# A change to a kernel

A Trainium2 kernel in Tile. Each change is traced through the code before it is run; then its result is given, and at the end why.

## The inputs

From the reference program:

~~~python
D_MODEL = 2048
BATCH = 1
SEQ = 256
DEPTH = 2
GRID_W = 64
POOL_WINDOWS = (2, 4, 8, 16)
POOL_GROUPS = 4
POOL_GROUP_W = D_MODEL // 16
POOL_W = POOL_GROUPS * POOL_GROUP_W
ATT_HEAD_DIM = 128
ATT_HEADS = (D_MODEL - POOL_W) // ATT_HEAD_DIM
ATT_KV_HEADS = 4
ATT_GROUP = ATT_HEADS // ATT_KV_HEADS
Q_W = ATT_HEADS * ATT_HEAD_DIM
KV_W = ATT_KV_HEADS * ATT_HEAD_DIM
Q_BLOCK = 128
ROPE_THETA = 10000.0
AB_IN_W = POOL_W + Q_W + 2 * KV_W
AB_OUT_W = POOL_W + Q_W
MLSTM_HEADS = 8
MLSTM_HEAD_DIM = D_MODEL // MLSTM_HEADS
MLSTM_W = MLSTM_HEADS * MLSTM_HEAD_DIM
MLSTM_CHUNK = 64
C_IN_W = 4 * MLSTM_W + 4 * MLSTM_HEADS
FORGET_BIAS = 3.0
D_FF = 5632
CONV_WIDTH = 3
NORM_EPS = 1e-6
kernel_name = "hybrid_pool_gqa_mlstm_convffn_encoder"
_drawn_inputs = setup_inputs
def setup_inputs(seed: int = 0) -> dict:
    key = jax.random.key(seed)
    ks = jax.random.split(key, 20)
    n_even = (DEPTH + 1) // 2
    n_odd = DEPTH // 2
    f32 = jnp.float32
    def dense(k, shape, fan_in):
        return jax.random.normal(k, shape, f32) * (fan_in ** -0.5)
    def gain(k, shape):
        return 1.0 + 0.02 * jax.random.normal(k, shape, f32)
    x = jax.random.normal(ks[0], (BATCH, SEQ, D_MODEL), f32)
    norm_mix = gain(ks[1], (DEPTH, D_MODEL))
    norm_ffn = gain(ks[2], (DEPTH, D_MODEL))
    w_in_ab = dense(ks[3], (n_even, D_MODEL, AB_IN_W), D_MODEL)
    pool_w = dense(ks[4], (n_even, POOL_GROUPS, POOL_GROUP_W, POOL_GROUP_W), POOL_GROUP_W)
    pool_scale = gain(ks[5], (n_even, POOL_W))
    q_norm = gain(ks[6], (n_even, ATT_HEAD_DIM))
    k_norm = gain(ks[7], (n_even, ATT_HEAD_DIM))
    w_out_ab = dense(ks[8], (n_even, AB_OUT_W, D_MODEL), AB_OUT_W)
    w_in_c = dense(ks[9], (n_odd, D_MODEL, C_IN_W), D_MODEL)
    gate_base = jnp.array([0.0, FORGET_BIAS, 0.0, FORGET_BIAS], f32)[None, :, None]
    b_gate_c = (gate_base + 0.1 * jax.random.normal(ks[10], (n_odd, 4, MLSTM_HEADS), f32)).reshape(
        n_odd, 4 * MLSTM_HEADS
    )
    h_norm_c = gain(ks[11], (n_odd, MLSTM_W))
    w_out_c = dense(ks[12], (n_odd, MLSTM_W, D_MODEL), MLSTM_W)
    w_up = dense(ks[13], (DEPTH, D_MODEL, 2 * D_FF), D_MODEL)
    conv_w = dense(ks[14], (DEPTH, CONV_WIDTH, 2 * D_FF), CONV_WIDTH)
    conv_b = 0.02 * jax.random.normal(ks[15], (DEPTH, 2 * D_FF), f32)
    w_down = dense(ks[16], (DEPTH, D_FF, D_MODEL), D_FF)
    return {
        "x": x,
        "norm_mix": norm_mix,
        "norm_ffn": norm_ffn,
        "w_in_ab": w_in_ab,
        "pool_w": pool_w,
        "pool_scale": pool_scale,
        "q_norm": q_norm,
        "k_norm": k_norm,
        "w_out_ab": w_out_ab,
        "w_in_c": w_in_c,
        "b_gate_c": b_gate_c,
        "h_norm_c": h_norm_c,
        "w_out_c": w_out_c,
        "w_up": w_up,
        "conv_w": conv_w,
        "conv_b": conv_b,
        "w_down": w_down,
    }
def setup_inputs(seed=0):
    import zlib
    import numpy as np
    out = dict(_drawn_inputs(seed))
    spreads = {}
    factors = {'pool_scale': 4.151,
     'q_norm': 8.0,
     'k_norm': 8.0,
     'h_norm_c': 23.05,
     'norm_ffn': 3.138,
     'conv_b': 3.208}
    for name, (base, spread) in spreads.items():
        noise = np.random.default_rng([zlib.crc32(name.encode()), seed]).standard_normal(out[name].shape)
        drawn = base * np.exp(spread * noise) if base else spread * noise
        out[name] = jnp.asarray(drawn.astype(out[name].dtype))
    for name, factor in factors.items():
        out[name] = (out[name] * factor).astype(out[name].dtype)
    return out
~~~

## The kernel

This version passes the check below. Parts that the changes do not touch are left out, as marked.

~~~python
from contextlib import ExitStack
import numpy as np
import concourse.bass as bass
import concourse.tile as tile
from concourse import mybir
from concourse._compat import with_exitstack
F32 = mybir.dt.float32
F32R = mybir.dt.float32r
AF = mybir.ActivationFunctionType
ALU = mybir.AluOpType
AX = mybir.AxisListType
PSUM = bass.MemoryType.PSUM
P = 128
D = 2048
S = 256
KT = D // P
# ... lines 17 to 25 left out
MD = 256
DFF = 5632
FT = DFF // P
FCH = [4, 8, 8, 8, 8, 8]
CH = 8
NEG = -1.0e30
NGATE = 96 + 8
WARM = 5
ATT_PARTS = [[4 + h for h in range(8)], [0, 1, 2, 3], [4 + h for h in range(8, 12)]]
ML_PARTS = [list(range(12)), list(range(12, 16))]
NG = 4 * KT
NB = D // 512
C_ID = 0
C_ONE = C_ID + P
C_CONV = C_ONE + P
C_PSC = C_CONV + 2 * 88 * 4
C_HN = C_PSC + 4
NC_ALL = C_HN + 16
A_QN = 0
A_COS = A_QN + 512
A_PW = A_COS + 512
A_INV = A_PW + 512
NC_ATT = A_INV + 1024
M_MSK = 0
M_BG = M_MSK + 512
NC_ML = M_BG + 1
class Stream:
    def __init__(self, nc, wpool, spool, srcs, load_ahead, split_ahead):
        self.nc, self.wpool, self.spool, self.srcs = nc, wpool, spool, srcs
# ... lines 55 to 73 stand in the diff
            then and then(c // n)
        self.hl[i] = hl
        self.n_split += 1
    def ahead(self, i, split=None):
        n = len(self.srcs)
        while self.n_load < min(n, i + self.la + 1):
            if self.n_load >= self.n_split + self.la - self.sa + 1:
                self.split()
            self.load()
        while self.n_split < min(n, i + (self.sa if split is None else split) + 1):
            self.split()
    def next(self):
        i = self.at
        self.ahead(i)
        self.at += 1
        return self.hl.pop(i)
class Weave:
    def __init__(self):
        self.t, self.q = 0.0, []
        self.free = {"pr": 2, "pt": 2, "qt": 2}
    def add(self, gen, delay=0.0):
        self.q.append([self.t + delay, gen])
    def wait(self, ready):
        while not ready():
            yield None
    def take(self, tag):
        yield from self.wait(lambda: self.free[tag])
        self.free[tag] -= 1
    def _run(self, e):
        try:
            d = next(e[1])
# ... lines 105 to 108 left out
        return d is not None
    def tick(self, dt):
        self.t += dt
        for e in list(self.q):
            if e[0] <= self.t and self._run(e):
                break
    def until(self, done):
        while not done():
            ran = False
            for e in sorted(self.q, key=lambda e: e[0]):
                self.t = max(self.t, e[0])
                ran = self._run(e)
                if ran:
                    break
            assert ran, "no task can run"
@with_exitstack
def trunk(ctx: ExitStack, tc: tile.TileContext, gx, xT, xn, call, catt, cml, weights, out):
# ... lines 126 to 131 left out
    actp = pool("act", 1)
# ... lines 133 to 137 left out
    mmp = pool("mm", 2, space=PSUM)
    psp = pool("ps", 4, space=PSUM)
    cst = cp.tile([P, NC_ALL], F32, tag="call", name="cst")
    gcol = cp.tile([P, NG], F32, tag="gcol", name="gcol")
    a_x = actp.tile([P, KT, S], F32, tag="B1", name="xT")
    x = xp.tile([P, 2, D], F32, tag="x", name="x")
    st = Stream(nc, wp, sp, weights, 5, 2)
    gx0 = actp.tile([P, NG + 2 * S], F32, tag="B0", name="gx0")
    ctx.enter_context(tc.manual_schedule(engines={mybir.EngineType.PE}))
    first = ExitStack()
    first.enter_context(tc.manual_schedule(engines={
# ... lines 149 to 151 left out
    st.load(2)
    st.load(2)
    for i in range(2, 8):
        nc.sync.dma_start(a_x[:, 2 * i : 2 * i + 2, :], xT[:, 2 * i - 2 : 2 * i, :])
        st.n_load < 5 and st.load()
    wv = Weave()
    ident = cst[:, C_ID : C_ID + P]
    ones = cst[:, C_ONE : C_ONE + P]
    def gain(n, k):
        c = n * KT + k
        return gcol[:, c : c + 1]
    def mm(out_, lhsT, rhs, start, stop):
        pe.matmul(out_, lhsT, rhs, start=start, stop=stop, skip_group_check=True)
    def rsqrt(ss, n, scale, name):
        t = smp.tile([P, n], F32, tag=f"rv{n}", name=f"rv_{name}")
        v.tensor_scalar(t, ss, scale, EPS, ALU.mult, ALU.add)
# ... lines 168 to 172 left out
        v.tensor_scalar(e, e, -0.5, 1.5, ALU.mult, ALU.add)
# ... lines 174 to 179 left out
    wps = psp.tile([P, 512], F32, tag="ps", name="wps")
    wact = smp.tile([P, 8], F32, tag="qss", name="wact")
    a.activation(wact, mhalf, AF.Copy)
    for i in range(WARM):
        pe.matmul(wps[:, :256], warm[:, :P], warm, start=True, stop=True, skip_group_check=True)
    class Norm:
        def __init__(self, n):
            self.n = n
            self.xx = actp.tile([P, KT, 2, S], F32R, tag="A", name=f"xx{n}")
            self.ss = smp.tile([P, 2, NB], F32, tag="nss", name=f"nss{n}")
            self.blocks, self.R, self.rcol = 0, None, None
        def at(self, k):
            wv.until(lambda: self.blocks > k // 4)
            return self.xx[:, k]
        def add(self, b):
            self.squares(b)
            wv.add(self.block(b), 3.0)
        def block(self, b):
            for k in (4 * b, 4 * b + 2):
                tr = psp.tile([P, 2, S], F32, tag="ps", name=f"xt{self.n}_{k}")
                for j in range(2):
                    for t in range(2):
                        c = (k + j) * P
                        pe.transpose(tr[:, j, t * P : t * P + P], x[:, t, c : c + P], ident)
# ... lines 204 to 221 left out
        def finish(self):
            n = self.n
            yield from wv.wait(lambda: self.blocks == NB)
            s2 = smp.tile([P, 2], F32, tag="nsum", name=f"nsum{n}")
            v.tensor_reduce(s2, self.ss, AX.X, ALU.add)
            self.rcol = rsqrt(s2, 2, 1.0 / D, f"n{n}")
            yield 2.5
            if n % 2 == 0:
                rr = dram.tile([2, P], F32, tag="rr", name=f"rr{n}")
                g.dma_start(rr.rearrange("t p -> p t"), self.rcol)
                R = sm1.tile([P, S], F32, tag="R", name=f"R{n}")
                g.dma_start(R.rearrange("p (t q) -> p t q", t=2), rr.unsqueeze(0).to_broadcast([P, 2, P]))
                self.R = R
                return
            dg = sm1.tile([P, 2, P], F32, tag="dg", name=f"dg{n}")
            for t in range(2):
                v.tensor_scalar_mul(dg[:, t, :], ident, self.rcol[:, t : t + 1])
            yield 1.0
            pr = psp.tile([P, 512], F32, tag="ps", name=f"npr{n}")
            mm(pr[:, 0:S], ones, dg.rearrange("p a b -> p (a b)"), True, True)
            R = sm1.tile([P, S], F32, tag="R", name=f"R{n}")
            v.tensor_copy(R, pr[:, 0:S])
            self.R = R
    def stat_group(act, kts, name):
        ps = mmp.tile([P, 2, 2, S], F32, tag="mm", name=name)
        stat_part(ps, act, kts, True, True)
        return ps
    def stat_part(ps, act, kts, first, last):
        n = len(kts)
        hl = None
        for i, k in enumerate(kts):
            if i % 4 == 0:
                hl = st.next()
            src = act(k)
            c = (i % 4) * 2 * P
            for m in range(2):
                mm(ps[:, m].rearrange("p a b -> p (a b)"), hl[:, 0, c + m * P : c + m * P + P],
                   src.rearrange("p a b -> p (a b)"), first and i == 0, False)
            for m in range(2):
                mm(ps[:, m, 1, :], hl[:, 1, c + m * P : c + m * P + P], src[:, 0, :], False,
                   last and i == n - 1)
            wv.tick(0.645)
    def mov_part(ps, act, kts, first, last):
        n = len(kts)
        hl = None
        for i, k in enumerate(kts):
            if i % 2 == 0:
                hl = st.next()
            src, c = act(k), i % 2 * 512
            wh, wl = hl[:, 0, c : c + 512], hl[:, 1, c : c + 512]
            for t in range(2):
                xh, xl = (src[:, j, t * P : t * P + P] for j in range(2))
                mm(ps[:, t], xh, wh, first and i == 0, False)
                mm(ps[:, t], xh, wl, False, False)
                mm(ps[:, t], xl, wh, False, last and i == n - 1)
            wv.tick(1.29)
    def mov_group(act, name, width=512, before=None, after=None):
        ps = mmp.tile([P, 2, 512 if width > 256 else width], F32, tag="mm", name=name)
        per = CH * P // width
        hl = None
        for k in range(KT):
            if k % per == 0:
                before and before(k)
                hl = st.next()
                after and after(k)
            src = act(k)
# ... lines 288 to 291 left out
            for t, i, j in terms:
                first, last = k == 0 and (width > 256 or t == 0), k == KT - 1 and (width > 256 or t == 1)
# ... lines 294 to 297 left out
    def gather(tp, ps, name):
        tb = tp.tile([P, 2, S], F32, tag="tb", name=f"tb_{name}")
        a.copy(tb, ps[:, :, 1, :])
        v.tensor_add(tb, ps[:, :, 0, :], tb)
        return tb
    def bc(ap, n):
        return ap.unsqueeze(1).to_broadcast([ap.shape[0], n, ap.shape[1]])
    def residual(ps, b, eng=None):
        for t in range(2):
            xs = x[:, t, b * 512 : b * 512 + 512]
            v.tensor_add(xs, xs, ps[:, t])
    def out_proj(cat, norm, name, parts, ready):
        pss = [mmp.tile([P, 2, 512], F32, tag="mm", name=f"op{name}_{i}") for i in range(2)]
        for i, kts in enumerate(parts):
# ... lines 312 to 316 left out
                ps = mmp.tile([P, 2, 512], F32, tag="mm", name=f"op{name}_{b}")
# ... lines 318 to 322 left out
    def attention_layer(norm, nxt):
        with ExitStack() as es:
            def lp(name, bufs):
                return es.enter_context(tc.tile_pool(name=name, bufs=bufs, reuse_waits="tile"))
            kp, tp, t1p = lp("att_c", 1), lp("att_t", 2), lp("att_1", 1)
# ... lines 328 to 331 left out
            def block(ps, ti, dst, name):
# ... lines 333 to 351 left out
                def scales():
                    s3 = ss.rearrange("p (t h) -> p t h", t=2)
# ... lines 354 to 361 left out
                if name == "k":
                    yield from wv.wait(lambda: norm.blocks == NB)
# ... lines 364 to 371 left out
                for h2 in range(2):
                    if name != "k":
                        yield from wv.take("qt")
                    tr = psp.tile([P, 2, S], F32, tag="ps", name=f"tr_{name}{h2}")
# ... lines 376 to 388 left out
            def head(h, qt, hh, kt, vt, rq):
                yield from wv.take("pr")
                kv = h // GROUP
                sc = psp.tile([P, 2, S], F32, tag="ps", name=f"sc{h}")
# ... lines 393 to 415 left out
                tr = psp.tile([P, 2, S], F32, tag="ps", name=f"ptr{h}")
# ... lines 417 to 423 left out
                yield from wv.wait(lambda: "v" in done)
                wv.free["pt"] += 1
                ov = psp.tile([P, 2, S], F32, tag="ps", name=f"ov{h}")
# ... lines 427 to 436 left out
            def xx(k):
# ... lines 438 to 453 left out
            def tables(k):
# ... lines 455 to 459 left out
                if k == 14:
                    for i in range(4):
                        gn = kc[:, A_QN + i * P : A_QN + (i + 1) * P]
                        tr = kc[:, A_COS + (i % 2) * 2 * P : A_COS + (i % 2 + 1) * 2 * P]
# ... lines 464 to 469 left out
            def q_block(ps, qb, gap):
                yield from wv.wait(lambda: qb == 0 or f"q{qb - 1}" in done)
                qt = []
                def dst(i):
                    qt.append(tp.tile([P, 2, 2, S], F32R, tag="qt", name=f"qt{qb}{i}"))
# ... lines 475 to 482 left out
            def pool_group(ps, g2):
# ... lines 484 to 514 left out
                py = psp.tile([P, 2, S], F32, tag="ps", name=f"py{g2}")
                for j in range(2):
                    mm(py[:, j, :], pw[:, 2 * g2 + j, :], pad[:, j, :S], True, True)
                for j in range(2):
                    c = cat(2 * g2 + j)
                    scale = cst[:, C_PSC + 2 * g2 + j : C_PSC + 2 * g2 + j + 1]
# ... lines 521 to 526 left out
            srcs = [(j, gx0[:, NG + j * S : NG + j * S + S], gx0[:, j : j + 1]) for j in range(2)]
# ... lines 528 to 562 left out
    def mlstm_layer(norm, nxt):
        with ExitStack() as es:
            def lp(name, bufs):
                return es.enter_context(tc.tile_pool(name=name, bufs=bufs, reuse_waits="tile"))
            kp, tp, t1p = lp("ml_c", 1), lp("ml_t", 2), lp("ml_1", 1)
# ... lines 568 to 572 left out
            def xx(k):
# ... lines 574 to 577 left out
            def gates(ps):
# ... lines 579 to 585 left out
                tr = psp.tile([P, S], F32, tag="ps", name="gtr")[:NGATE]
# ... lines 587 to 591 left out
                rb = t1p.tile([40, 4, S], F32, tag="at", name="rows_b")
                la, le, ll, B, gg, M, E, on = (r[:, j, :] for r in (ra, rb) for j in range(4))
# ... lines 594 to 613 left out
                cols = psp.tile([P, 2, 2, 40], F32, tag="ps", name="cols")
# ... lines 615 to 625 left out
            def scaled(ps, name, scale):
                u = gather(tp, ps, name)
                v.scalar_tensor_tensor(u, u, scale, bc(norm.R, 2), ALU.mult, ALU.mult)
                r = tp.tile([P, 2, 2, S], F32R, tag=name[0] + "hl", name=f"hl_{name}")
                a.copy(r[:, 0], u)
# ... lines 631 to 636 left out
            up = kc[:, M_MSK + 2 * P : M_MSK + 3 * P]
            masks = [low, upz, zlow, up]
            def head(h, q, kk, vt, hh):
                yield from wv.wait(lambda: gate)
# ... lines 641 to 646 left out
                for (t, d, c, n, o), mk in zip(blocks, masks):
                    v.scalar_tensor_tensor(arg[:, o : o + n], G[:, d, c : c + n], mc[:, 0, h, t, d : d + 1],
                                           mk, ALU.subtract, ALU.min)
                a.activation(arg, arg, AF.Exp)
                yield 5.5
                qk = psp.tile([P, 2, S], F32, tag="ps", name=f"qk{h}")
                for t in range(2):
                    for e in range(2):
                        q_h, q_l = (q[:, i, e, t * P : t * P + P] for i in range(2))
                        mm(qk[:, t, :], q_h, kk[:, 0, e, :], t == 0 and e == 0, False)
                        mm(qk[:, t, :], q_h, kk[:, 1, e, :], False, False)
                        mm(qk[:, t, :], q_l, kk[:, 0, e, :], False, t == 1 and e == 1)
                den = smp.tile([P, 4], F32, tag="den", name=f"den{h}")
                for i, (t, d, c, n, o) in enumerate(blocks):
                    v.scalar_tensor_tensor(arg[:, o : o + n], qk[:, t, c : c + n], 1.0, arg[:, o : o + n],
                                           ALU.mult, ALU.mult, accum_out=den[:, i : i + 1])
                r = smp.tile([P, 4], F32, tag="denr", name=f"denr{h}")
                v.scalar_tensor_tensor(r, den, -1.0, den, ALU.mult, ALU.max)
                v.tensor_max(r, r, mc[:, 1, h].rearrange("p t d -> p (t d)"))
                v.reciprocal(r, r)
                A = t1p.tile([P, 2, S], F32, tag="Amat", name=f"A{h}")
                v.tensor_scalar_mul(A[:, 0, :], arg[:, P : 3 * P], r[:, 1:2])
                v.scalar_tensor_tensor(A[:, 0, 0:P], arg[:, 0:P], r[:, 0:1], A[:, 0, 0:P], ALU.mult, ALU.add)
                v.tensor_scalar_mul(A[:, 1, :], arg[:, 3 * P : 5 * P], r[:, 2:3])
                v.scalar_tensor_tensor(A[:, 1, P:S], arg[:, 5 * P : 6 * P], r[:, 3:4], A[:, 1, P:S],
                                       ALU.mult, ALU.add)
                yield 5.0
                tr = psp.tile([P, 2, S], F32, tag="ps", name=f"atr{h}")
                for s_ in range(2):
                    for t in range(2):
                        pe.transpose(tr[:, s_, t * P : t * P + P], A[:, t, s_ * P : s_ * P + P], ident)
                at = t1p.tile([P, 2, 2, S], F32R, tag="at", name=f"at{h}")
                a.copy(at[:, 0], tr)
                v.tensor_sub(at[:, 1], tr, at[:, 0].bitcast(F32))
                yield 3.2
                av = psp.tile([P, 2, MD], F32, tag="ps", name=f"av{h}")
                for t in range(2):
                    for s_ in range(2):
                        a_h, a_l = (at[:, i, s_, t * P : t * P + P] for i in range(2))
                        vh, vl = (vt[:, i, s_, hh * MD : hh * MD + MD] for i in range(2))
                        mm(av[:, t, :], a_h, vh, t == 0 and s_ == 0, False)
                        mm(av[:, t, :], a_h, vl, False, False)
                        mm(av[:, t, :], a_l, vh, False, t == 1 and s_ == 1)
                ss = smp.tile([P, 2], F32, tag="hss", name=f"hss{h}")
                hn = tp.tile([P, 2, MD], F32, tag="hn", name=f"hn{h}")
# ... lines 692 to 694 left out
                for t in range(2):
                    a.activation(hn[:, t, :], av[:, t, :], AF.Copy, scale=r[:, t : t + 1])
                hns[h] = hn
            def gated(ps, heads):
                og = t1p.tile([P, 2, len(heads) * MD], F32, tag="og", name=f"og{heads[0]}")
                for t in range(2):
                    a.activation(og[:, t, :], ps[:, t, :], AF.Exp, scale=nrcol[:, t : t + 1])
                yield 1.2
                for i, h in enumerate(heads):
                    o = og[:, :, i * MD : i * MD + MD]
                    v.tensor_scalar_add(o, o, 1.0)
                    for t in range(2):
                        tc.keep_in_program_order(v.reciprocal(o[:, t], o[:, t]))
                        yield 2.5
                    yield from wv.wait(lambda: h in hns)
                    hn = hns[h]
                    tc.keep_in_program_order(v.tensor_mul(hn, hn, o))
                    yield 4.5
                    tr = psp.tile([P, 2, S], F32, tag="ps", name=f"htr{h}")
                    for e in range(2):
                        for t in range(2):
                            pe.transpose(tr[:, e, t * P : t * P + P], hn[:, t, e * P : e * P + P], ident)
                    for e in range(2):
                        c = cat(2 * h + e)
                        gn = cst[:, C_HN + 2 * h + e : C_HN + 2 * h + e + 1]
                        a.activation(c[:, 0, :], tr[:, e, :], AF.Copy, scale=gn)
                        v.scalar_tensor_tensor(c[:, 1, :], tr[:, e, :], gn, c[:, 0, :].bitcast(F32),
                                               ALU.mult, ALU.subtract)
                    done.add(h)
            hns, done = {}, set()
            wv.add(norm.finish(), 6.0)
            for hp in range(MH // 2):
                vf = t1p.tile([P, 2, 512], F32, tag="vf", name=f"mvf{hp}")
                for c, n in ((0, MD + 32), (MD, MD)) if hp == 0 else ((0, 512),):
                    ps = mov_group(xx, f"mv{hp}_{c}", n)
                    if hp + c == 0:
                        wv.until(lambda: norm.rcol is not None)
                        wv.add(gates(ps))
                    n = min(n, 512 if hp else MD)
                    for t in range(2):
                        a.activation(vf[:, t, c : c + n], ps[:, t, :n], AF.Copy, scale=norm.rcol[:, t : t + 1])
                vt = t1p.tile([P, 2, 2, 512], F32R, tag="vt", name=f"mvt{hp}")
                a.copy(vt[:, 0], vf)
                v.tensor_sub(vt[:, 1], vf, vt[:, 0].bitcast(F32))
                if hp == 0:
                    nrcol = kp.tile([P, 2], F32, tag="nrcol", name="nrcol")
                    v.tensor_scalar_mul(nrcol, norm.rcol, -1.0)
                for hh in range(2):
                    h = 2 * hp + hh
                    q = scaled(stat_group(xx, list(range(KT)), f"mq{h}"), f"q{h}", MD ** -0.5)
                    kk = scaled(stat_group(xx, list(range(KT)), f"mk{h}"), f"k{h}", 1.0)
                    wv.add(head(h, q, kk, vt, hh))
                wv.add(gated(mov_group(xx, f"mo{hp}"), [2 * hp, 2 * hp + 1]))
            def ready(i):
                wv.until(lambda: set(range(6 + 2 * i)) <= done)
            out_proj(cat, nxt, "1", ML_PARTS, ready)
    def ffn_layer(layer, norm, nxt):
        with ExitStack() as es:
# ... lines 753 to 768 stand in the diff
                    a.activation(y[:, j, :], u[:, j, :], AF.Identity, scale=cw(tl, 1), bias=cw(tl, 3))
                    v.scalar_tensor_tensor(y[:, j, 1:S], u[:, j, 0 : S - 1], cw(tl, 0), y[:, j, 1:S],
# ... lines 771 to 781 stand in the diff
                n = len(kts)
                def terms(i, k, hl):
                    t, c0, c1 = parts[i]
                    ps = pss[i][:, : c1 - c0]
                    wh, wl = (hl[:, j, k % 2 * 512 + c0 : k % 2 * 512 + c1] for j in range(2))
                    xh, xl = (gt[:, k, j, t * P : t * P + P] for j in range(2))
                    mm(ps, xh, wh, k == kts[0], False)
                    mm(ps, xh, wl, False, False)
                    mm(ps, xl, wh, False, k == kts[-1])
                for k in kts[:-2]:
                    if k % 2 == 0:
                        hl = st.next()
                    for i in range(2):
                        terms(i, k, hl)
                hl = st.next()
                for i, (t, c0, c1) in enumerate(parts):
                    for k in kts[-2:]:
                        terms(i, k, hl)
# ... lines 800 to 829 stand in the diff
    norms.append(Norm(2))
    ffn_layer(0, norms[1], norms[2])
    norms.append(Norm(3))
    mlstm_layer(norms[2], norms[3])
    ffn_layer(1, norms[3], None)
def _stat(w, kts):
    k = len(kts)
    t = w.reshape(k, P, 2, P)[:, :, :, :]
    return t.reshape(k // 4, 4, P, 2, P).transpose(0, 2, 1, 3, 4).reshape(k // 4, P, CH * P)
def _mov(w):
    return w.reshape(-1, 2, P, 512).transpose(0, 2, 1, 3).reshape(-1, P, CH * P)
def _out_chunks(w, parts):
    t = w.reshape(KT, P, D)
    def some(kts, c):
        return _mov(t[kts][:, :, c : c + 512].reshape(len(kts) * P, 512))
    out = [some(kts, c) for kts in parts for c in (0, 512)]
    return np.concatenate(out + [some(sum(parts, []), c) for c in range(1024, D, 512)])
def _att_chunks(w_in, w_out):
    pool_w, q_w = 512, HEADS * HD
    cols = [pool_w + q_w, pool_w, pool_w + q_w + 512, pool_w + 512, pool_w + 1024]
    a = [_mov(w_in[:, c : c + 512]) for c in cols]
    a += [_stat(w_in[:, c : c + 256], range(KT)) for c in (0, 256)]
    return np.concatenate(a), _out_chunks(w_out, ATT_PARTS)
def _ml_chunks(w_in, w_out):
    a = []
    for hp in range(MH // 2):
        c = 2 * D + hp * 512
        a.append(_mov(w_in[:, c : c + 512]) if hp else _stat(w_in[:, c + MD : c + 512], range(KT)))
        for h in (2 * hp, 2 * hp + 1):
            for part in (0, 1):
                c = part * D + h * MD
                a.append(_stat(w_in[:, c : c + 256], range(KT)))
        wo = w_in[:, 3 * D + hp * 512 : 3 * D + hp * 512 + 512]
        a.append(_mov(wo))
    return np.concatenate(a), _out_chunks(w_out, ML_PARTS)
def _up_chunks(w):
    t = w.reshape(KT // 4, 4, P, 2, FT, P)
    return np.ascontiguousarray(t.transpose(4, 0, 2, 1, 3, 5)).reshape(FT * (KT // 4), P, CH * P)
def _down_chunks(w):
    out, k0 = [], 0
    for n in FCH:
        rows = w[k0 * P : (k0 + n) * P]
# ... lines 872 to 888 stand in the diff
    row = np.repeat(np.arange(rows), GRID_W).astype(np.float32)
    col = np.tile(np.arange(GRID_W), rows).astype(np.float32)
    half = HD // 2
    inv = (1.0 / (np.float32(THETA) ** (np.arange(0, half, 2, dtype=np.float32) / np.float32(half)))).astype(np.float32)
    ar, ac = row[:, None] * inv[None, :], col[:, None] * inv[None, :]
    ang = np.concatenate([ar, ar, ac, ac], axis=-1).astype(np.float32)
    cos, sin = np.cos(ang), np.sin(ang)
    sign = np.tile(np.repeat(np.array([-1.0, 1.0], np.float32), 32), 2)
    sin = sin * sign[None, :]
    cs = np.stack([cos.reshape(2, P, HD), sin.reshape(2, P, HD)])
    cs = cs.transpose(2, 0, 1, 3).reshape(P, 512).astype(np.float32)
    t = np.arange(S)
    cnt = np.stack([np.clip(t + w // 2, 0, S) - np.clip(t - w // 2, 0, S) for w in WINDOWS])
    invc = np.broadcast_to((np.float32(1.0) / cnt.astype(np.float32)).reshape(1, -1), (P, 4 * S))
    i = np.arange(P)
    low = np.where(i[None, :] <= i[:, None], 0.0, NEG).astype(np.float32)
    up = np.where(i[None, :] >= i[:, None], 0.0, NEG).astype(np.float32)
    z = np.zeros((P, P), np.float32)
    masks = np.concatenate([z, low, up, z], axis=1)
    return cs, invc, masks
def kernel(**inputs):
    import concourse.bacc as _bacc
    from concourse.bass_utils import run_bass_kernel_spmd as _run
    f32 = np.float32
    i = {k: np.ascontiguousarray(val) for k, val in inputs.items()}
    cs, invc, masks = _constants()
    def per_part(vec):
        return vec.reshape(-1, P).T
    gains = np.concatenate(
        [per_part(i[n][l]) for l in range(2) for n in ("norm_mix", "norm_ffn")], axis=1)
    conv = []
    for l in range(2):
        parts = [per_part(i["conv_w"][l, j]) for j in range(3)] + [per_part(i["conv_b"][l])]
        conv.append(np.stack(parts, axis=2).reshape(P, 88 * 4))
    call = np.concatenate(
        [np.eye(P, dtype=f32), np.ones((P, P), f32)] + conv
        + [per_part(i["pool_scale"][0]), per_part(i["h_norm_c"][0])], axis=1)
    assert call.shape[1] == NC_ALL
    def rolled(vec):
        return vec.reshape(2, 2, 32)[:, ::-1].reshape(HD)
    def rep(vec):
        return np.broadcast_to(vec.reshape(1, -1), (P, vec.size))
    qn, kn = i["q_norm"][0], i["k_norm"][0]
    catt = np.concatenate(
        [rep(qn), rep(rolled(qn)), rep(kn), rep(rolled(kn)), cs,
         i["pool_w"][0].transpose(1, 0, 2).reshape(P, 512), invc], axis=1)
    assert catt.shape[1] == NC_ATT
    bgate = np.zeros((2, 2, 32), f32)
    bgate[:, :, :MH] = i["b_gate_c"][0].reshape(2, 2, MH).transpose(1, 0, 2)
    cml = np.concatenate([masks, bgate.reshape(P, 1)], axis=1)
    wgate = i["w_in_c"][0][:, 4 * D :].reshape(KT, P, 2, 2, MH).transpose(1, 0, 3, 2, 4).reshape(P, KT, 32)
    wv0 = i["w_in_c"][0][:, 2 * D : 2 * D + MD].reshape(KT, P, MD).transpose(1, 0, 2)
    m_g = np.concatenate([wv0, wgate], axis=2).reshape(P, KT * (MD + 32))
    a_in, a_out = _att_chunks(i["w_in_ab"][0], i["w_out_ab"][0])
    m_in, m_out = _ml_chunks(i["w_in_c"][0], i["w_out_c"][0])
    xT = i["x"][0].T.reshape(KT, P, S).transpose(1, 0, 2)
    arrays = {
        "gx": np.concatenate([gains, xT[:, 0:2].reshape(P, 2 * S)], axis=1), "xT": xT[:, 2:],
        "xn": i["x"][0].reshape(2, P, D).transpose(1, 0, 2),
        "call": call, "catt": catt, "cml": cml, "m_g": m_g,
        "a_in": a_in, "a_out": a_out, "m_in": m_in, "m_out": m_out,
    }
# ... lines 951 to 956 stand in the diff
    o = nc.dram_tensor("out", (P, 2, D), F32, kind="ExternalOutput").ap()
# ... lines 958 to 965 stand in the diff
    with tile.TileContext(nc, schedule_with_timeline_sim=True) as tc:
        trunk(tc, t["gx"], t["xT"], t["xn"], t["call"], t["catt"], t["cml"], weights, o)
    r = _run(nc, [{f"in_{k}": val for k, val in arrays.items()}], core_ids=[0])
    y = r.results[0]["out"]
    return np.ascontiguousarray(y.transpose(1, 0, 2)).reshape(1, S, D)
~~~

## The check

Each version is built for the chip and then run in the instruction-level simulator with its race detector on. The run must end, and the outputs must be finite and agree with the reference within bounds. A version can fail by a data race, a semaphore race, a deadlock, NaN or inf, wrong values, a read of memory that it has not written, or a refusal by the build. The simulator fills memory that was never written with NaN and refuses most reads of bytes that still belong to an earlier tile. Tile gives a tile its slot at its first write; tiles of one tag take their slots in the order in which the code first writes them, while other ready work may be reordered; a deadlock over slots is found when the kernel is built.

## Change 1, to the kernel above

~~~diff
--- before.py
+++ after.py
@@ -55,19 +55,34 @@
         self.la, self.sa = load_ahead, split_ahead
         self.w, self.hl = {}, {}
         self.n_load = self.n_split = self.at = 0
+        self.more = None
+    def home(self, i, raw):
+        if self.more is None or i >= self.more[2]:
+            return self.wpool if raw else self.spool
+        return ((self.wpool if i % 7 < 6 else self.more[0]) if raw else
+                (self.spool if i % 5 < 4 else self.more[1]))
     def load(self, pieces=1):
         i = self.n_load
-        width = self.srcs[i].shape[-1]
+        src = self.srcs[i]
+        kind, src, plus = src if isinstance(src, tuple) else ("plain", src, None)
+        width = src.shape[-1]
         n = width // pieces
-        w = self.wpool.tile([P, CH * P], F32, tag="w", name=f"w{i}")
+        w = self.home(i, True).tile([P, CH * P], F32, tag="w", name=f"w{i}")
         for c in range(0, width, n):
-            self.nc.sync.dma_start(w[:, c : c + n], self.srcs[i][:, c : c + n])
-        self.w[i] = w, n, width
+            self.nc.sync.dma_start(w[:, c : c + n], src[:, c : c + n])
+        if plus is not None:
+            self.nc.gpsimd.dma_start(w[:, :width], plus, accum_op=ALU.add)
+        self.w[i] = w, n, width, kind
         self.n_load += 1
     def split(self, then=None):
         i = self.n_split
-        w, n, width = self.w.pop(i)
-        hl = self.spool.tile([P, 2, CH * P], F32R, tag="hl", name=f"hl{i}")
+        w, n, width, kind = self.w.pop(i)
+        hl = self.home(i, False).tile([P, 2, CH * P], F32R, tag="hl", name=f"hl{i}")
+        if kind == "one":
+            self.one = w
+        if kind == "two":
+            self.nc.vector.tensor_add(w[:, 0:512], w[:, 0:512], self.one[:, 0:512])
+            self.nc.vector.tensor_add(w[:, 512:1024], w[:, 512:1024], w[:, 0:512])
         for c in range(0, width, n):
             (self.nc.vector.tensor_copy if i + c == 0 else self.nc.scalar.copy)(hl[:, 0, c : c + n], w[:, c : c + n])
             self.nc.vector.tensor_sub(hl[:, 1, c : c + n], w[:, c : c + n], hl[:, 0, c : c + n].bitcast(F32))
@@ -753,16 +768,13 @@
             def lp(name, bufs):
                 return es.enter_context(tc.tile_pool(name=name, bufs=bufs, reuse_waits="tile"))
             tp = lp(f"ff{layer}", 2)
+            xsp = cp1 = lp(f"fs{layer}", 1)
             def cw(tl, j):
                 c = C_CONV + layer * 88 * 4 + tl * 4 + j
                 return cst[:, c : c + 1]
             def xx(k):
                 return norm.at(k)
-            def up(f, gt, i):
-                ps = stat_group(xx, list(range(KT)), f"up{layer}_{f}")
-                wv.until(lambda: norm.R is not None)
-                u = gather(tp, ps, f"up{layer}_{f}")
-                v.tensor_mul(u, u, bc(norm.R, 2))
+            def tail(u, f, gt, i):
                 y = tp.tile([P, 2, S], F32, tag="y", name=f"y{layer}_{f}")
                 for j in range(2):
                     tl = f + j * FT
@@ -771,11 +783,111 @@
                                            ALU.mult, ALU.add)
                     v.scalar_tensor_tensor(y[:, j, 0 : S - 1], u[:, j, 1:S], cw(tl, 2), y[:, j, 0 : S - 1],
                                            ALU.mult, ALU.add)
-                s_ = tp.tile([P, S], F32, tag="silu", name=f"s{layer}_{f}")
-                a.activation(s_, y[:, 0, :], AF.Silu)
+                s_ = y[:, 0, :]
+                a.activation(s_, s_, AF.Silu)
                 v.tensor_mul(s_, s_, y[:, 1, :])
                 a.copy(gt[:, i, 0, :], s_)
                 v.tensor_sub(gt[:, i, 1, :], s_, gt[:, i, 0, :].bitcast(F32))
+            def up(f, gt, i):
+                ps = mmp.tile([P, 2, 2, S], F32, tag="mm", name=f"up{layer}_{f}")
+                for q in range(KT // 4):
+                    stat_part(ps, xx, list(range(4 * q, 4 * q + 4)), q == 0, q == KT // 4 - 1)
+                    if q < KT // 4 - 1:
+                        yield
+                wv.until(lambda: norm.R is not None)
+                u = gather(tp, ps, f"up{layer}_{f}")
+                v.tensor_mul(u, u, bc(norm.R, 2))
+                tail(u, f, gt, i)
+            def sums():
+                vv = actp.tile([P, 2, KT // 2, S], F32, tag="B1", name=f"v{layer}")
+                for h in range(2):
+                    ks = slice(8 * h, 8 * h + 8)
+                    v.tensor_add(vv[:, 0], norm.xx[:, ks, 0, :].bitcast(F32), norm.xx[:, ks, 1, :].bitcast(F32))
+                    yield 5.0
+                    q = vv[:, 0].rearrange("p (a k) (t c) -> p a k t c", k=2, t=2)
+                    a11, a21, a12, a22 = (q[:, :, k, t, :] for k in range(2) for t in range(2))
+                    raw = vv[:, 1].rearrange("p k s -> p (k s)").rearrange("p (j a c) -> p j a c", j=4, a=4)
+                    s1, s2, s3, s4 = (raw[:, j] for j in range(4))
+                    v.tensor_sub(s1, a21, a22)
+                    v.tensor_add(s3, a11, a21)
+                    yield 3.0
+                    v.scalar_tensor_tensor(s2, s1, -1.0, a11, ALU.mult, ALU.subtract)
+                    v.tensor_sub(s4, s3, a12)
+                    v.tensor_sub(s4, s4, a22)
+                    yield 4.0
+                    for j in range(4):
+                        hi, lo = (sx[:, j, 4 * h : 4 * h + 4, i, :] for i in range(2))
+                        a.copy(hi, raw[:, j])
+                        v.tensor_sub(lo, raw[:, j], hi.bitcast(F32))
+                        yield 2.0
+            def product(bank, act, w, c, first, last):
+                (xh, xl), (wh, wl) = act, (w[:, j, c : c + 512] for j in range(2))
+                mm(bank, xh, wh, first, False)
+                mm(bank, xh, wl, False, False)
+                mm(bank, xl, wh, False, last)
+                wv.tick(0.68)
+            def block_of(k, t):
+                return [norm.xx[:, k, j, t * P : t * P + P] for j in range(2)]
+            def sum_of(j, p):
+                return [sx[:, j, p, i, :] for i in range(2)]
+            def quads(fs, gt, i0, name):
+                banks = {}
+                m = KT // 2
+                for p in range(m):
+                    ends = p == 0, p == m - 1
+                    for k in range(3):
+                        hl = st.next()
+                        if p == 0:
+                            if k == 0:
+                                two = mmp.tile([P, 2, 512], F32, tag="mm", name=f"p13_{name}")
+                                banks[1], banks[3] = two[:, 0], two[:, 1]
+                            else:
+                                for j in ((5, 7), (6, 4))[k - 1]:
+                                    banks[j] = psp.tile([P, 512], F32, tag="ps", name=f"p{j}_{name}")
+                        left = ((1, block_of(2 * p, 0)), (3, sum_of(3, p))), \
+                            ((5, sum_of(0, p)), (7, sum_of(2, p))), ((6, sum_of(1, p)), (4, block_of(2 * p + 1, 1)))
+                        for n, (j, act) in enumerate(left[k]):
+                            product(banks[j], act, hl, n * 512, *ends)
+                        if p == m - 1 and k == 0:
+                            c12 = cp1.tile([P, 512], F32, tag="c12", name=f"c12_{name}")
+                            a.copy(c12, banks[1])
+                        if p == m - 1 and k == 2:
+                            c12, c21, c22 = decode(banks, c12, name)
+                            wv.add(finish(c12, c22, fs[2:], gt, i0 + 2, name), 7.0)
+                        yield
+                for p in range(0, m, 2):
+                    hl = st.next()
+                    for n in range(2):
+                        product(banks[1], block_of(2 * (p + n) + 1, 0), hl, n * 512, False, p + n == m - 1)
+                    if p == m - 2:
+                        c11 = cp1.tile([P, 512], F32, tag="c11", name=f"c11_{name}")
+                        a.activation(c11, banks[1], AF.Copy, scale=norm.rcol[:, 0:1])
+                        wv.add(finish(c11, c21, fs[:2], gt, i0, name), 4.0)
+                    yield
+            def decode(banks, c12, name):
+                r1 = norm.rcol[:, 1:2]
+                c21 = cp1.tile([P, 512], F32, tag="c21", name=f"c21_{name}")
+                c22 = cp1.tile([P, 512], F32, tag="c22", name=f"c22_{name}")
+                v.tensor_add(c12, c12, banks[6])
+                v.tensor_add(c21, c12, banks[7])
+                a.activation(c21, c21, AF.Copy, scale=r1)
+                a.activation(c12, c12, AF.Copy, scale=n0)
+                v.scalar_tensor_tensor(c12, banks[3], n0, c12, ALU.mult, ALU.add)
+                v.scalar_tensor_tensor(c12, banks[5], n0, c12, ALU.mult, ALU.add)
+                v.scalar_tensor_tensor(c22, banks[5], r1, c21, ALU.mult, ALU.add)
+                v.scalar_tensor_tensor(c21, banks[4], r1, c21, ALU.mult, ALU.subtract)
+                return c12, c21, c22
+            def finish(top, bottom, fs, gt, i0, name):
+                for n, f in enumerate(fs):
+                    tr = psp.tile([P, 2, S], F32, tag="ps", name=f"tr{layer}_{f}")
+                    for j in range(2):
+                        for t, src in enumerate((top, bottom)):
+                            c = (2 * j + n) * P
+                            pe.transpose(tr[:, j, t * P : t * P + P], src[:, c : c + P], ident)
+                    u = tp.tile([P, 2, S], F32, tag="tb", name=f"tb_{layer}_{f}")
+                    a.copy(u, tr)
+                    tail(u, f, gt, i0 + n)
+                    yield 2.5
             def down_end(gt, b, kts):
                 parts = [(0, 0, 512), (1, 0, 512)]
                 pss = [psp.tile([P, 512], F32, tag="ps", name=f"end{i}") for i in range(2)]
@@ -800,30 +912,47 @@
                     xs = x[:, t, b * 512 + c0 : b * 512 + c1]
                     v.tensor_add(xs, xs, pss[i][:, : c1 - c0])
                     nc.sync.dma_start(out[:, t, b * 512 + c0 : b * 512 + c1], xs)
-            def down(c, gt, last):
+            def down(c, gt, b):
                 kts = list(range(FCH[c]))
-                for b in range(NB):
-                    if last and nxt is None and b == NB - 1:
-                        down_end(gt, b, kts)
-                        break
-                    ps = mmp.tile([P, 2, 512], F32, tag="mm", name=f"dn{layer}_{c}_{b}")
-                    mov_part(ps, lambda k: gt[:, k], kts, True, True)
-                    residual(ps, b)
-                    if last and nxt is None:
-                        nc.sync.dma_start(out[:, :, b * 512 : b * 512 + 512], x[:, :, b * 512 : b * 512 + 512])
-                    elif last:
-                        nxt.add(b)
+                last = c == len(FCH) - 1
+                if last and nxt is None and b == NB - 1:
+                    down_end(gt, b, kts)
+                    return
+                ps = mmp.tile([P, 2, 512], F32, tag="mm", name=f"dn{layer}_{c}_{b}")
+                for k in range(0, len(kts), 2):
+                    mov_part(ps, lambda k: gt[:, k], kts[k : k + 2], k == 0, k == len(kts) - 2)
+                    if k < len(kts) - 2:
+                        yield
+                residual(ps, b)
+                if last and nxt is None:
+                    nc.sync.dma_start(out[:, :, b * 512 : b * 512 + 512], x[:, :, b * 512 : b * 512 + 512])
+                elif last:
+                    nxt.add(b)
+                yield
             wv.add(norm.finish(), 4.0)
-            f, gts = 0, []
-            for c, n in enumerate(FCH):
-                gt = actp.tile([P, 8, 2, S], F32R, tag=f"B{c % 2}", name=f"g{layer}_{c}")
-                gts.append(gt)
-                for i in range(n):
-                    up(f, gt, i)
-                    f += 1
-                if c:
-                    down(c - 1, gts[c - 1], False)
-            down(len(FCH) - 1, gts[-1], True)
+            sx = xsp.tile([P, 4, KT // 2, 2, P], F32R, tag="sx", name=f"sx{layer}")
+            n0 = xsp.tile([P, 1], F32, tag="n0", name=f"n0_{layer}")
+            def sums_ready():
+                yield from wv.wait(lambda: norm.R is not None)
+                v.tensor_scalar_mul(n0, norm.rcol[:, 0:1], -1.0)
+                yield from sums()
+            wv.add(sums_ready(), 8.0)
+            st.la, st.sa, st.more = 7, 3, (lp(f"fw{layer}", 1), lp(f"fh{layer}", 1), st.at + len(_ffn_plan()))
+            gts, run = {}, {}
+            for step in _ffn_plan():
+                kind, c = step[:2]
+                if kind != "d" and c not in gts:
+                    gts[c] = actp.tile([P, 8, 2, S], F32R, tag=f"B{c % 2}", name=f"g{layer}_{c}")
+                key = step[:3]
+                if key not in run:
+                    f0 = sum(FCH[:c])
+                    run[key] = (up(f0 + step[2], gts[c], step[2]) if kind == "n" else
+                                down(c, gts[c], step[2]) if kind == "d" else
+                                quads([f0 + 4 + j for j in range(4)], gts[c], 4, f"{layer}_{c}"))
+                next(run[key], None)
+            for e in run.values():
+                assert next(e, None) is None
+            st.la, st.sa, st.more = 5, 2, None
     norms = [Norm(0), None]
     norms[1] = Norm(1)
     attention_layer(norms[0], norms[1])
@@ -872,17 +1001,67 @@
         out += [_mov(rows[:, c : c + 512]) for c in range(0, D, 512)]
         k0 += n
     return np.concatenate(out)
-def _ffn_order():
-    seq, u, d = [], 0, 0
+def _ffn_plan():
+    plan = []
     for c, n in enumerate(FCH):
-        seq += [("u", u + i) for i in range(4 * n)]
-        u += 4 * n
+        whole = n - 4 if c else n
+        fill = [("n", c, i) for i in range(whole)]
         if c:
-            m = FCH[c - 1] // 4 * 8
-            seq += [("d", d + i) for i in range(m)]
-            d += m
-    m = FCH[-1] // 4 * 8
-    seq += [("d", d + i) for i in range(m)]
+            down = [("d", c - 1, b) for b in range(NB)]
+            fill = fill[:2] + down[:1] + fill[2:3] + down[1:2] + fill[3:] + down[2:]
+        slots = []
+        for e in fill:
+            slots += [e] * (4 if e[0] == "n" else FCH[e[1]] // 2)
+        if not c:
+            plan += slots
+            continue
+        m, late = KT // 2, c == len(FCH) - 1
+        here = [[] for _ in slots]
+        if c > 1:
+            for k in range(4):
+                here[k + 1].append(("s", c - 1, 0))
+        first, end = (0, len(slots)) if c == 1 else (8, len(slots)) if not late else (6, 24)
+        for k in range(3 * m):
+            here[first + k * (end - first) // (3 * m)].append(("s", c, 0))
+        if late:
+            for k in range(4):
+                here[end + k].append(("s", c, 0))
+        for e, extra in zip(slots, here):
+            plan += [e] + extra
+    for b in range(NB):
+        plan += [("d", len(FCH) - 1, b)] * (FCH[-1] // 2)
+    return plan
+def _quad_chunks(w):
+    out = []
+    for c in range(1, len(FCH)):
+        f = sum(FCH[:c]) + FCH[c] - 4
+        t = w.reshape(KT // 2, 2, P, 2, FT, P)[:, :, :, :, f : f + 4]
+        t = t.reshape(KT // 2, 2, P, 2, 2, 2, P).transpose(0, 1, 4, 2, 3, 5, 6).reshape(KT // 2, 2, 2, P, 512)
+        b11, b12, b21, b22 = (t[:, k, n] for k in range(2) for n in range(2))
+        def two(l, r):
+            return np.concatenate([l, r], axis=2)
+        out.append(np.stack([two(b11, b22), two(b12, b12), two(b22, b21)], axis=1))
+        out.append(two(b21[0::2], b21[1::2])[:, None])
+    n = len(FCH) - 1
+    return (np.ascontiguousarray(np.concatenate(out[0::2]).reshape(n, KT // 2, 3, P, CH * P)),
+            np.ascontiguousarray(np.concatenate(out[1::2]).reshape(n, KT // 4, P, CH * P)))
+def _ffn_order(up, dn, qm, qe):
+    pos, seq = {}, []
+    d0 = [sum(FCH[:c]) // 2 * NB for c in range(len(FCH))]
+    for step in _ffn_plan():
+        kind, c, i = step
+        n = pos.get(step, 0)
+        pos[step] = n + 1
+        if kind == "n":
+            seq.append(up[(sum(FCH[:c]) + i) * 4 + n])
+        elif kind == "d":
+            seq.append(dn[d0[c] + i * (FCH[c] // 2) + n])
+        elif n < 3 * (KT // 2):
+            p, k = n // 3, n % 3
+            w = [qm[c - 1, p, j] for j in range(3)]
+            seq.append((w[0], ("one", w[1], w[0]), ("two", w[2], None))[k])
+        else:
+            seq.append(qe[c - 1, n - 3 * (KT // 2)])
     return seq
 def _constants():
     rows = S // GRID_W
@@ -951,6 +1130,7 @@
     for l in range(2):
         arrays[f"up{l}"] = _up_chunks(i["w_up"][l])
         arrays[f"dn{l}"] = _down_chunks(i["w_down"][l])
+        arrays[f"qm{l}"], arrays[f"qe{l}"] = _quad_chunks(i["w_up"][l])
     arrays = {k: np.ascontiguousarray(val) for k, val in arrays.items()}
     nc = _bacc.Bacc("TRN2", target_bir_lowering=False, num_devices=1)
     t = {k: nc.dram_tensor(f"in_{k}", val.shape, F32, kind="ExternalInput").ap() for k, val in arrays.items()}
@@ -958,8 +1138,7 @@
     def chunks(name):
         return [t[name][j] for j in range(arrays[name].shape[0])]
     def ffn(l):
-        u, d = chunks(f"up{l}"), chunks(f"dn{l}")
-        return [(u if w == "u" else d)[j] for w, j in _ffn_order()]
+        return _ffn_order(chunks(f"up{l}"), chunks(f"dn{l}"), t[f"qm{l}"], t[f"qe{l}"])
     n = 3 * (MD + 32)
     vg = [t["m_g"][:, c : min(c + n, m_g.shape[1])] for c in range(0, m_g.shape[1], n)]
     weights = chunks("a_in") + chunks("a_out") + ffn(0) + vg + chunks("m_in") + chunks("m_out") + ffn(1)
~~~

### Trace

1. Hunks in order.
- `Stream`: `home` picks a pool by `i % 7` and `i % 5`. `load` adds a GpSimd accumulate DMA into `w`. `split` keeps `self.one` and adds two `tensor_add` into `w`. Tags `w`, `hl`.
- `ffn_layer` head: pool `fs` (bufs 1); `up` is split into `tail` and a generator.
- Body: in-place Silu on `y`; `sums` (tile `vv`, tag `B1`; `sx`); `quads` (tags `mm`, `ps`); `decode` (`c12`, `c21`, `c22`, `n0`); `finish` (tags `ps`, `tb`).
- `down` becomes a generator per `b`; pools `fw`, `fh`; `la, sa = 7, 3`; a plan loop.
- Host: `_ffn_plan`, `_quad_chunks`, `_ffn_order`, arrays `qm`, `qe`.

2. Algebra, right-hand operands. The chunks are w0=[b11|b22], w1=[b12|b12], w2=[b22|b21].
- k=0 is plain w0.
- k=1 is w1 plus accumulated w0, so [b12+b11 | b12+b22].
- k=2: the left half becomes b22+b12+b11; the right half becomes b21+b22+b12+b11.
- `self.one` is set at the split just before each "two" of the same quad, because other chunks between them are plain.

3. Left-hand operands. s1=a21−a22, s3=a11+a21, s2=−s1−a11=a22−a21−a11, s4=a11+a21−a12−a22.
- P1=a11·b11, P3=s4·b22, P5=s1(b11+b12), P7=s3(b12+b22), P6=s2(b11+b12+b22), P4=a22·(sum of all four b).
- P1+P6 = −a11(b12+b22) + (a22−a21)(b11+b12+b22). Adding P7 gives U = −a21·b11 + a22(b11+b12+b22).
- U+P5 = −a21b11 + a22b22 + a21b11 + a21b12 = a21b12+a22b22, which is c22.
- `c21 = banks[4]*r1 − c21` = a22b21 + a21b11, which is c21.
- P1+P6+P3+P5 = −a11b12 − a11b22 + (a22−a21)b22 + (a11+a21−a12−a22)b22 = −a11b12 − a12b22. Times `n0` = −rcol0, this is c12.
- c11 = P1 + a12·b21, accumulated with `first=False`. `two[:, 0]` and `two[:, 1]` are separate banks, so the start on bank 3 leaves the bits of bank 1 set.
- In `finish`, column `(2*j+n)*P` matches the host layout (gate/up, tile, 128). The products are right.

4. Accumulate DMA. The Trainium skill, "DMA: Bandwidth & Descriptors", states that accumulation is done from GpSimd and must wait for the earlier DMA to complete. The issuer is `nc.gpsimd`, both dtypes are F32, and both DMAs write the same tile `w`, a tracked write-after-write. This closes.

5. Are `sx` and `n0` traced before their readers?
- Chunk c=0 has 16 slots of 4×0.645, so the clock advances 41.3. `sums_ready` starts at 8.0 once `norm.R` is set; `up` forces that by slot 4 at the latest, near t≈10–15.
- `sums` yields 5+3+4+8=20 per half, 40 in total, plus tick rounding. Half h=0 is finished near t≈35, half h=1 near t≈55–58.
- For c=1, `first, end = 0, 32`, and quad step k follows slot `k*32//24`. Step 0 comes after slot 0 at t≈44 and reads `sum_of(3, 0)`, which belongs to h=0 and is already written.
- h=1 columns are first read at p=4, step 12, after slot 16, at about 41+16×2.58+12×1.36≈99. This closes.

6. Tag `B1`, one slot, shared by `vv` and `gts[1]`.
- `gts[1]` is first written in `tail` after slot 3 of c=1, at t≈41.3+10.3+3×1.36≈56.
- `vv` is first written near t≈12–15, so it takes the slot first. Its readers need only `xx` and `sx`.
- The last `sums` steps (`a.copy(hi, raw)`, `v.tensor_sub(lo, ...)`) fall at about the same clock as that `tail`. If they are traced after it, `a.copy(gt...)` waits for the release of `vv`, whose readers come later in the trace.
- Only PE is shown under a lasting `manual_schedule`, so ACT and DVE work can be reordered, and those readers do not depend on later PE work. No cycle follows.

7. Tag `mm`, two slots.
- `two` is taken at step 0 and held until c11, four slots into the next chunk (`here[k + 1]`). The other slot cycles through `up` and `down` tiles. Each is finished before the next fill entry starts, and is freed by `gather` or `residual`.
- In c=1, `up` 0 holds one slot and `two` takes the other.
- In c=2, the old `two` ends at slot 4 and the new one is taken at slot 8 (slot 6 in the late chunk). The late tail runs after slots 24–27. At most two tiles are ever live.

8. Tag `ps`, four slots.
- Banks 5, 7, 6 and 4 take all four until `decode`. Any other PE write to a `ps` tile inside that window would be a cycle on the in-order PE.
- `norm.at` forces all `block` tasks during the first `up`, and `npr` is allocated before `R` is set; both precede the first quad.
- In c=1 the last step follows slot `23*32//24`=30. `finish(c12, c22)` starts 7.0 later, and its `tr` needs only `decode`. Its second `tr` follows 2.5 later.
- In c=2, c11 comes after slot 4 and `finish` starts 4.0 later. The second `tr` is traced about 7–8 after c11.
- The new step 0 follows slot 8 and step 1 follows slot 9: five slots, about 13, after c11. Both `tr` precede the `ps` banks.
- In the late chunk, step k follows slot `6 + k*18//24`, so steps 0 and 1 both follow slot 6. Step 1 starts 2×2.58+1.36=6.5 after c11.
- The first `tr` fires at about 4.5. The second is due at about 7.0–7.2, which lands inside step 1 (6.5–7.9), where only banks 5 and 7 are taken. Step 2 follows slot 7, 2.58 later, and takes banks 6 and 4. The second `tr` gets a free slot, and `a.copy(u, tr)` frees it. This closes narrowly.

9. Readers of `gts[c]` tiles 4–7.
- `down(c)` b=0 starts at slot 8 of the next chunk and reads tiles 0,1 there. It reads tiles 4,5 at slot 10 and 6,7 at slot 11.
- Tiles 4,5 come from the `finish` traced by about slot 7, and tiles 6,7 were written earlier.
- Late chunk: c11 after slot 27, then four more slots (10.3) cover 4.0+2.5.
- `gts[c+1]` reuses the slot of `gts[c−1]` only after all of its `down` steps, which lie in chunk c.

10. `c12`, `c21`, `c22` and `c11` have one slot each. The previous tiles' readers, the `finish` transposes, are traced long before the next allocation. Each `decode` instruction has at most one PSUM input.

11. Weight slots. With `la=7`, the ring is six from `wp` plus one from `fw`; `hl` is four plus one. The pool sizes are in left-out lines. A "one" tile is held until the next quad step is split, at most two chunks later, while loads stay seven ahead of the consumer. DMA loads wait on slots, but block no split of an earlier chunk. Indices at or above `more[2]` go to the home pools, so the local pools are empty at exit.

12. Space. Added per partition: `sx` 32 KiB, four `c` tiles 8 KiB, `fw` 4 KiB, `fh` 8 KiB; the `silu` tiles free 2 KiB. The pool declarations and the attention and mLSTM pool totals are left out, so the total cannot be formed.

13. Precision. The sums are formed in fp32 and then split into hi and lo parts, the same three-term scheme as `mov_part`, with modest growth from the summed operands.

14. No certain fault was found. The riskiest new access is the second `tr` in the late chunk against the four `ps` banks, closed by the 4.0 delay in `wv.add(finish(c11, c21, ...), 4.0)`. SBUF space is the remaining open risk. The forecast is a pass.

Verdict before the run: it passes the check (chance of passing: 62 in 100).

### Result

The version passed the check. It also gave the right result on a Trainium2 chip.

## Why change 1 passed

A near version deadlocked:

~~~text
DeadlockException: Deadlock detected!
Tile hl94_2709 (needed by I-2710, InstTensorCopy from kernel.py::87) is waiting for a slot of tag 'hl' of pool 'fh0' (bufs=1); all of that tag's slots are held by hl89_2594.
Tile w104_2845 (needed by I-2846, InstDMACopy from kernel.py::72) is waiting for a slot of tag 'w' of pool 'fw0' (bufs=1); all of that tag's slots are held by w97_2684.
Tile up0_2_2637 (needed by I-2643, InstMatmult from kernel.py::179) is waiting for a slot of tag 'mm' of pool 'mm' (bufs=2); all of that tag's slots are held by up0_0_2416, up0_1_2547.
[cut]
~~~

From that version to this one:

~~~diff
--- before.py
+++ after.py
@@ -793,5 +793,6 @@
                 for q in range(KT // 4):
                     stat_part(ps, xx, list(range(4 * q, 4 * q + 4)), q == 0, q == KT // 4 - 1)
-                    yield
+                    if q < KT // 4 - 1:
+                        yield
                 wv.until(lambda: norm.R is not None)
                 u = gather(tp, ps, f"up{layer}_{f}")
@@ -799,14 +800,13 @@
                 tail(u, f, gt, i)
             def sums():
-                vv = actp.tile([P, KT, S], F32, tag="B1", name=f"v{layer}")
+                vv = actp.tile([P, 2, KT // 2, S], F32, tag="B1", name=f"v{layer}")
                 for h in range(2):
                     ks = slice(8 * h, 8 * h + 8)
-                    v.tensor_add(vv[:, ks], norm.xx[:, ks, 0, :].bitcast(F32), norm.xx[:, ks, 1, :].bitcast(F32))
+                    v.tensor_add(vv[:, 0], norm.xx[:, ks, 0, :].bitcast(F32), norm.xx[:, ks, 1, :].bitcast(F32))
                     yield 5.0
-                    q = vv[:, ks].rearrange("p (a k) (t c) -> p a k t c", k=2, t=2)
+                    q = vv[:, 0].rearrange("p (a k) (t c) -> p a k t c", k=2, t=2)
                     a11, a21, a12, a22 = (q[:, :, k, t, :] for k in range(2) for t in range(2))
-                    hi = sx[:, :, 4 * h : 4 * h + 4, 0, :]
-                    lo = sx[:, :, 4 * h : 4 * h + 4, 1, :]
-                    s1, s2, s3, s4 = (lo[:, j].bitcast(F32) for j in range(4))
+                    raw = vv[:, 1].rearrange("p k s -> p (k s)").rearrange("p (j a c) -> p j a c", j=4, a=4)
+                    s1, s2, s3, s4 = (raw[:, j] for j in range(4))
                     v.tensor_sub(s1, a21, a22)
                     v.tensor_add(s3, a11, a21)
@@ -817,6 +817,7 @@
                     yield 4.0
                     for j in range(4):
-                        a.copy(hi[:, j], lo[:, j].bitcast(F32))
-                        v.tensor_sub(lo[:, j], lo[:, j].bitcast(F32), hi[:, j].bitcast(F32))
+                        hi, lo = (sx[:, j, 4 * h : 4 * h + 4, i, :] for i in range(2))
+                        a.copy(hi, raw[:, j])
+                        v.tensor_sub(lo, raw[:, j], hi.bitcast(F32))
                         yield 2.0
             def product(bank, act, w, c, first, last):
~~~

The plan loop calls `next(run[key], None)` once per slot, and `_ffn_plan` gives each `("n", c, i)` entry exactly 4 slots. `up` must therefore finish within four calls. The line `if q < KT // 4 - 1: yield` makes it yield three times, so the fourth call runs the last `stat_part` and then `gather` and `tail`. `gather` reads `ps`, which frees its `mm` slot before the next entries need one.

The near version yields after all four quarters. Its `gather` is not traced until the closing `for e in run.values()` loop, where its `tb` tile comes after those of `finish`, whose transposes stand behind the waiting matmuls on PE, so each `up` tile stays live. `mm` has `bufs=2`: `up0_0_2416` and `up0_1_2547` hold both slots and `up0_2_2637` waits, as the message says. The waits on `hl` of `fh0` and `w` of `fw0` are likely consequences: `hl89` waits for stalled matmuls and `w97` for its split. Tile found this while building, so no program reached a chip.

The rule comes from the code and the message: a tile keeps its slot until its last access, read or write, so a tag's live tiles cannot exceed `bufs`. `down` has the same guard, `if k < len(kts) - 2`.

The trace in hindsight. The forecast was right. Step 7 decided it: each `up` tile is finished before the next entry, though it never counted yields against the four slots.

False: step 7, "four slots into the next chunk": `here[k + 1]` ends after slot 4, the fifth; step 8's c11 timings use the right slot. Steps 5 and 8 give c=1 32 slots; it has 24, since each `down` of chunk 0 takes `FCH[0] // 2` = 2. Quad step k therefore follows slot k: step 12 follows slot 12, near t≈91 and still after the h=1 sums, and the last step follows slot 23, not 30.

Step 11's ring sizes and step 12's space rested on left-out lines; step 6's reordering and step 8's narrow timing rested on estimates. The pass settles all four.

To carry over. When a routine becomes a generator driven by a fixed number of `next` calls, count its yields: the code after the last yield, which reads and frees a PSUM tile, should run within those calls, or the tag's slots can fill up.
